# A change to a kernel

A Trainium2 kernel in raw Bass. Each change is traced through the code before it is run; then its result is given, and at the end why.

## The inputs

From the reference program:

~~~python
D_MODEL = 1024
BATCH = 1
SEQ = 512
DEPTH = 2
GRID_W = 64
CTX_LEN = 256
N_MIXERS = 3
CHUNK = 64
CONV_K = 3
Q_BLOCK = 128
ROPE_BASE = 10000.0
EPS = 1e-6
ADA_CHUNKS = 6
GDN_HEADS = 8
GDN_HEAD_K = 128
GDN_HEAD_V = 128
GDN_KW = GDN_HEADS * GDN_HEAD_K
GDN_VW = GDN_HEADS * GDN_HEAD_V
GDN_IN = 2 * GDN_KW + 2 * GDN_VW + 4 * GDN_HEADS
SSD_INNER = 2 * D_MODEL
SSD_HEAD_DIM = 64
SSD_HEADS = SSD_INNER // SSD_HEAD_DIM
SSD_GROUPS = 8
SSD_STATE = 128
SSD_GN = SSD_GROUPS * SSD_STATE
SSD_CONV_CH = SSD_INNER + 2 * SSD_GN
SSD_IN = SSD_INNER + SSD_CONV_CH + 2 * SSD_HEADS
MLA_HEADS = 16
MLA_NOPE = 64
MLA_ROPE = 32
MLA_V = 64
MLA_Q_RANK = 768
MLA_KV_RANK = 256
MLA_IN = MLA_Q_RANK + MLA_KV_RANK + MLA_ROPE
N_EXPERTS = 16
EXPERT_FF = 1024
EC_CAPACITY = 2
F32 = jnp.float32
FOX_HEADS = 8
FOX_HEAD_DIM = 64
FOX_WIDTH = FOX_HEADS * FOX_HEAD_DIM
POOL_WINDOWS = (2, 4, 8, 16)
POOL_GROUPS = len(POOL_WINDOWS)
POOL_WIDTH = D_MODEL - FOX_WIDTH
LRU_WIDTH = D_MODEL
def setup_inputs(seed=0):
    out = dict(first_inputs(seed))
    for name, value in second_inputs(seed + 1).items():
        if name != "x":
            out[name + "_2"] = value
    return out
def setup_inputs(seed=0):
    import zlib
    import numpy as np
    out = dict(_drawn_inputs(seed))
    spreads = {}
    factors = {'gdn_norm_g': 2.979,
     'ssd_conv_b': 3.357,
     'ssd_d': 3.058,
     'od_b_a_2': 58.953,
     'od_b_x_2': 25.003,
     'norm2_g': 2.932}
    for name, (base, spread) in spreads.items():
        noise = np.random.default_rng([zlib.crc32(name.encode()), seed]).standard_normal(out[name].shape)
        drawn = base * np.exp(spread * noise) if base else spread * noise
        out[name] = __import__('jax').numpy.asarray(drawn.astype(out[name].dtype))
    for name, factor in factors.items():
        out[name] = (out[name] * factor).astype(out[name].dtype)
    return out
~~~

## The kernel

This version passes the check below. Parts that the changes do not touch are left out, as marked.

~~~python
from contextlib import ExitStack, contextmanager
import numpy as np
import concourse.bass as bass
from concourse import mybir
F32 = mybir.dt.float32
U32 = mybir.dt.uint32
ALU = mybir.AluOpType
ACT = mybir.ActivationFunctionType
AX = mybir.AxisListType
P = 128
D = 1024
KT = D // P
HALF_K = KT // 2
NX, NC = 512, 256
T = NX + NC
TC, TX = NC // P, NX // P
TT = TC + TX
# ... lines 18 to 23 left out
NE, FF = 16, 1024
# ... lines 25 to 33 left out
TILES = P // GROUP
ORDER = (tuple(range(TT)), tuple(reversed(range(TC))) + tuple(reversed(range(TC, TT))))
class Marks:
    def __init__(self, sem, *names):
        self.sem, self.names = sem, names
# ... lines 39 to 43 left out
    def __init__(self, sem, steps):
        self.sem, self.steps = sem, steps
# ... lines 46 to 48 left out
    def __init__(self, nc, ctx, slots):
        self.slots = slots
        self.buf = ctx.enter_context(nc.sbuf_tensor("weight_ring", [P, slots, SLOT], F32))
        self.extra = None
        self.arrived = [nc.alloc_semaphore(name=f"weights_arrived_{s}") for s in range(2 * slots)]
        self.used = [nc.alloc_semaphore(name=f"weights_used_{s}") for s in range(2 * slots)]
        self.loads, self.index, self.issued = [], {}, 0
        self.slot, self.before, self.times, self.turn = [], [], [], []
        self.last, self.count, self.turns, self.wide, self.next = {}, {}, {}, 0, 0
    def plan(self, name, source, wide=False, slot=None):
# ... lines 59 to 74 left out
        self.last[slot] = n
# ... lines 76 to 81 left out
        slot, sources = self.slot[n], self.loads[n]
        if len(sources) == 1:
            return [self.part(slot, sources[0].shape)]
        _, a, b = sources[0].shape
# ... lines 86 to 89 left out
        sources = self.loads[n]
        if len(sources) == 1:
            return self.parts(n)[0]
        _, a, b = sources[0].shape
# ... lines 94 to 114 left out
class Core:
    def __init__(self, nc, ctx, dram):
        self.nc, self.ctx, self.dram = nc, ctx, dram
        self.bank = [ctx.enter_context(nc.psum_tensor(f"bank{i}", [P, 512], F32)) for i in range(8)]
        self.stages, self.buffers = 0, 0
    def sb(self, ctx, name, *shape):
        self.buffers += 1
        return ctx.enter_context(self.nc.sbuf_tensor(f"{name}_b{self.buffers}", [P, *shape], F32))
    @contextmanager
    def stage(self, *names):
        self.stages += 1
        sems = [self.nc.alloc_semaphore(name=f"{n}_s{self.stages}") for n in names]
# ... lines 127 to 141 left out
def constants(core):
    nc, ctx, dram = core.nc, core.ctx, core.dram
    core.ident = core.sb(ctx, "ident", P)
    core.ones = core.sb(ctx, "ones", P)
    core.tri = core.sb(ctx, "tri", 2, P)
    core.strict = core.sb(ctx, "strict", 2, P)
    core.level = core.sb(ctx, "level", len(LEVELS), P)
    core.iota = core.sb(ctx, "iota", 2 * CAPX)
    core.zero = core.sb(ctx, "zero", 1)
    core.eps = core.sb(ctx, "eps", 1)
    pieces, at = {}, 0
    for name, _ in VECTORS:
# ... lines 154 to 156 left out
    groups = -(-at // P)
    core.cols = core.sb(ctx, "cols", groups * P)
    core.col0 = {name: first for name, (first, _) in pieces.items()}
    width = {n: int(np.prod(dram[n].shape)) for n in HEADED}
    heads = core.sb(ctx, "heads", sum(width.values()))
    core.head, first = {}, 0
    for n in HEADED:
        core.head[n] = heads[:, first:first + width[n]]
        first += width[n]
    core.c2 = core.sb(ctx, "c2", KT, 2)
    copies = []
    for name, (first, n) in pieces.items():
        source, done = flat_rows(dram[name]), 0
# ... lines 170 to 174 left out
    with ExitStack() as own:
        rows = core.sb(own, "vector_rows", groups, P)
        with core.stage("rows_loaded", "rows_blank", "made", "turned", "copied") as (
                block, rows_loaded, rows_blank, made, turned, copied):
            @block.sync
            def _(sp):
# ... lines 181 to 183 left out
                for n in HEADED:
                    letters = " ".join("abcd"[:len(dram[n].shape)])
                    source = dram[n].rearrange(f"{letters} -> ({letters})")
# ... lines 187 to 189 left out
            def _(pool):
# ... lines 191 to 197 left out
                pool.iota(core.iota[:], [[1, 2 * CAPX]], base=0, channel_multiplier=0,
                          allow_small_or_imprecise_dtypes=True).then_inc(made, 1)
# ... lines 200 to 212 left out
                for n, s in enumerate(LEVELS):
                    view = core.level[:, n, :].rearrange("p (b s) -> p b s", s=2 * s)
                    last = pool.affine_select(out=view, in_=view, pattern=[[2 * s, P // (2 * s)], [0, 2 * s]],
                                              compare_op=ALU.is_ge, fill=0.0, base=2 * s - 1,
                                              channel_multiplier=-1)
# ... lines 218 to 241 left out
def columns(core, name, index=0, count=KT):
    first = core.col0[name] + index * count
    return core.cols[:, first:first + count]
# ... lines 245 to 250 left out
        last = pe.matmul(bank[group, :], core.c32[:, k, :], w[:, k, :], start=(k < TILES), stop=(k >= KT - TILES))
# ... lines 252 to 254 left out
        last = pe.matmul(target[:, 2 * c:2 * c + 2], rows[:, c * P:(c + 1) * P], core.ada_pick[:], start=True, stop=True)
# ... lines 256 to 265 left out
def ada(core, X):
    mod = core.mods[0]
    with ExitStack() as own, core.stage("moved", "m", "turned", "laid") as (block, moved, m, turned, laid):
        rows = core.sb(own, "ada_rows", ADA_FIRST, 512)
# ... lines 270 to 276 left out
        def _(pe):
            def turn(j):
# ... lines 279 to 306 left out
class Renorm:
# ... lines 308 to 310 left out
    def __init__(self, core, own, sems, groups, X, ready, bank, junk, xn=None, hT=None, factor=None, shift=None, M=None,
                 gain=None, residual=True, scalar_rows=(0,), free=None):
        names = (self.POST if M else ()) + (self.PRE if hT else ())
        self.sem = dict(zip(names, sems))
        self.core, self.groups, self.X, self.M, self.gain, self.residual = core, groups, X, M, gain, residual
        self.ready, self.bank, self.junk, self.xn, self.hT = ready, bank, junk, xn, hT
        self.factor, self.shift, self.scalar_rows, self.free = factor, shift, scalar_rows, free
        n = sum(len(g) for g in groups)
        self.ss, self.rms, self.inv = (core.sb(own, x, n) for x in ("sum_squares", "rms", "inverse_rms"))
        if M:
            self.post_ss, self.post_rms, self.post_inv = (core.sb(own, x, n) for x in (
                "post_squares", "post_rms", "post_inverse"))
        self.junked = 0
# ... lines 324 to 333 left out
    def square(self, act, source, sums, n, sem):
        if self.junked:
            act.wait_ge(*self.junked)
        act.activation(self.junk, source, ACT.Square, accum_out=sums[:, n:n + 1]).then_inc(sem, 1)
# ... lines 338 to 371 left out
    def wait_joined(self, engine, g, q):
        if not self.M:
            self.ready(engine, g, q)
        else:
            engine.wait_ge(self.sem["joined" if self.residual else "gained"], self.first(g) + q + 1)
# ... lines 377 to 407 left out
    def wait_scaled(self, engine, g, q):
        if q in self.scalar_rows:
            engine.wait_ge(self.sem["scaled_on_scalar"], self.on_scalar(g, q))
        else:
            engine.wait_ge(self.sem["scaled_on_vector"], self.on_vector(g, q))
    def turn(self, pe, g, after=None):
# ... lines 414 to 424 left out
    def move_on_scalar(self, act, g):
        for q, n, t in self.rows(g):
            act.wait_ge(self.sem["turned"], 2 * n + 1)
            for k in range(4):
                source, target = self.bank(g, q, 0)[:, k * P:(k + 1) * P], self.hT(t)[:, k, :]
# ... lines 430 to 448 left out
def norm_rows(core, X, groups, sources, hT, factor, shift, xn, last_load, gain_source=None, loaded_before=None):
    names = (Renorm.POST if gain_source is not None else ()) + Renorm.PRE
    G = len(groups)
    with ExitStack() as own, core.stage("gain_loaded", *[f"loaded{g}" for g in range(G)], *names) as (
            block, gain_loaded, *sems):
        loaded, sems = loaded_before or sems[:G], sems[G:]
# ... lines 455 to 461 stand in the diff
        @block.sync
        def _(sp):
            for g in range(G if sources else 0):
                for target, source in sources(g):
                    sp.dma_start(target, source).then_inc(loaded[g], 16)
            if gain is not None:
                sp.dma_start(gain[:], gain_source.partition_broadcast(P)).then_inc(gain_loaded, 16)
            core.ring.feed(sp, last_load)
# ... lines 470 to 481 left out
                if g:
                    steps.move_on_scalar(act, g - 1)
            steps.move_on_scalar(act, G - 1)
# ... lines 485 to 493 stand in the diff
                steps.scale_on_vector(dve, g)
                if g:
                    steps.move_on_vector(dve, g - 1)
            steps.move_on_vector(dve, G - 1)
        @block.tensor
        def _(pe):
            for g in range(G):
                steps.turn(pe, g, g - 2 if g >= 2 else None)
# ... lines 502 to 505 left out
def conv_project(core, hT, jobs, taps, bias, last_load, side=(), complete=False, skip=None, chain=None):
    nc = core.nc
    with ExitStack() as own, core.stage("projected", "padded", "convolved", "activated", "squared",
# ... lines 509 to 592 left out
        def _(act):
# ... lines 594 to 600 left out
            for n, (_, _, ch, kind, target) in enumerate(jobs):
# ... lines 602 to 612 left out
                act.activation(r[:, SEQ0 + 1 + half - NC:CV + 1], b[:, 0:half], ACT.Copy).then_inc(padded, 1)
# ... lines 614 to 685 left out
class Narrow:
    def __init__(self, core, own, n, tokens, banks):
        self.core, self.n = core, n
        self.lane = 32 if n <= 32 else 64
        self.tiles = P // self.lane
        self.runs = [(i * (tokens // len(banks)), (i + 1) * (tokens // len(banks))) for i in range(len(banks))]
        self.banks = [core.bank[b] for b in banks]
        self.pad = core.sb(own, "narrow_weight", KT, self.lane)
        self.pick = core.sb(own, "narrow_pick", n)
        self.parts = core.sb(own, "narrow_parts", tokens)
# ... lines 696 to 708 left out
        for (a, b), bank in zip(self.runs, self.banks):
# ... lines 710 to 715 left out
        for r, ((a, b), bank) in enumerate(zip(self.runs, self.banks)):
            dve.wait_ge(multiplied, r + 1)
            dve.tensor_copy(self.parts[:, a:b], bank[:, 0:b - a]).then_inc(copied, 1)
    def turn(self, pe, acc, copied):
# ... lines 720 to 724 left out
class Decays:
    def __init__(self, core, ctx, tag, heads):
        self.heads = heads
        self.step = core.sb(ctx, f"{tag}_step", TT, 2, heads)
        self.g = core.sb(ctx, f"{tag}_g", TT, 2, heads)
        self.cum = core.sb(ctx, f"{tag}_cum", TT, 2, heads)
        self.from_start = core.sb(ctx, f"{tag}_from_start", TT, 2, heads)
        self.to_end = core.sb(ctx, f"{tag}_to_end", TT, 2, heads)
        self.whole = core.sb(ctx, f"{tag}_whole", TT, 2, heads)
class DecayChain:
    NAMES = ("narrow_laid", "narrow_multiplied", "narrow_copied", "narrow_turned", "decay_on_vector",
             "decay_on_scalar", "decay_summed")
    def __init__(self, core, own, load, H, bias, a_log, dec, with_beta):
        n = 2 * H
        self.core, self.load, self.H, self.n, self.bias, self.a_log, self.dec = core, load, H, n, bias, a_log, dec
        self.with_beta = with_beta
        self.first = n if with_beta else 0
        width = self.first + n
        self.narrow = Narrow(core, own, width, T, (6, 7))
        self.x, self.ax, self.ex = (core.sb(own, name, TT, n) for name in ("gate_x", "gate_abs", "gate_exp"))
        self.a = core.sb(own, "gate_a", n)
        self.acc = core.bank[4][:, 0:TT * width].rearrange("p (t n) -> p t n", n=width)
        self.sums = core.bank[6][:, 0:TT * n].rearrange("p (t d h) -> p t d h", d=2, h=H)
        self.wholes = core.bank[7][:, 0:TT * n].rearrange("p (t n) -> p t n", n=n)
    def begin(self, sems):
        (self.laid, self.multiplied, self.copied, self.turned, self.on_vector, self.on_scalar, self.summed) = sems
# ... lines 751 to 756 left out
    def turn(self, pe):
# ... lines 758 to 779 left out
    def gates(self, dve):
# ... lines 781 to 818 left out
def delta_scan(core, qT, kT, V, O, dec, h0, last_load):
# ... lines 820 to 837 left out
    with ExitStack() as own, core.stage("pe_f", "pe_b", "dve_f", "dve_b", "act_f", "act_b", "pool_f", "pool_b",
# ... lines 839 to 853 left out
        U = core.sb(own, "d_u", 2, GQ, P)
# ... lines 855 to 863 left out
        S = core.sb(own, "d_state", 2, GQ, P)
# ... lines 865 to 1231 left out
def gemm_seven(core, src, groups, tiles, evac, last_load, T, on_scalar=False, tail=None, heads=None):
# ... lines 1233 to 1244 left out
        S = core.sb(own, "token_block_sums", 3, src.shape[1] // 2, half)
        C = core.sb(own, "product_parts", 2 if on_scalar else 1, 7, HN)
        first = core.sb(own, "first_product", 2, 1, HN)
# ... lines 1248 to 1252 left out
        steps = tail.steps(core, own, tail_sems, row_groups, rows_ready, tail_bank) if tail else None
# ... lines 1254 to 1491 left out
class JoinTail:
    def __init__(self, core, own, X, M, gain_source, hT=None, factor=None, out=None):
        self.core, self.X, self.M, self.gain_source, self.hT = core, X, M, gain_source, hT
        self.factor, self.out = factor, out
        self.gain = core.sb(own, "gain_row", D)
        self.junk = core.sb(own, "squares", D)
    def names(self):
        return ("gain_loaded", "rows_stored") + Renorm.POST + (Renorm.PRE if self.hT is not None else ())
    def steps(self, core, own, sems, groups, ready, bank):
        self.gain_loaded, self.rows_stored, *rest = sems
        hT = self.hT
# ... lines 1503 to 1505 left out
    def load(self, sp):
        sp.dma_start(self.gain[:], self.gain_source.partition_broadcast(P)).then_inc(self.gain_loaded, 16)
    def wait_rows(self, dve):
        pass
    def wait_loaded(self, dve):
        dve.wait_ge(self.gain_loaded, 16)
    def store(self, sp, steps, g):
        if self.out is not None:
            for q, n, t in steps.rows(g):
                sp.wait_ge(steps.sem["joined"], n + 1)
                sp.dma_start(self.out[:, t, :], self.X[:, t, :]).then_inc(self.rows_stored, 16)
    def end(self, sp, groups):
# ... lines 1518 to 1525 stand in the diff
        return self.X[:, t - self.first, :]
    def steps(self, core, own, sems, groups, ready, bank):
        self.rows_loaded, self.normed_stored, *self.rows_stored = sems[:5]
        self.groups = groups
        def free(engine, g, q):
            if self.in_place(g):
                engine.wait_ge(self.rows_stored[g], 32)
        return Renorm(core, own, sems[5:], groups, self.row, ready, bank, self.junk,
# ... lines 1534 to 1539 left out
    def load(self, sp):
        for t in range(self.first, TT):
            sp.dma_start(self.row(t), self.source(t)).then_inc(self.rows_loaded, 16)
    def wait_rows(self, dve):
        dve.wait_ge(self.rows_loaded, 16 * (TT - self.first))
    def store_rows(self, sp, steps, g):
        for q, n, t in steps.rows(g):
            steps.ready(sp, g, q)
            sp.dma_start(self.core.x_dram[t * P:(t + 1) * P, :], self.row(t)).then_inc(self.rows_stored[g], 16)
    def store_normed(self, sp, steps, g):
        for q, n, t in steps.rows(g):
# ... lines 1551 to 1563 stand in the diff
class Heads:
    NAMES = ("gate_spread", "gate_copied", "head_squared", "head_mean", "head_rooted", "head_inverse", "gated",
             "gated_turned", "turned_on_scalar", "turned_on_vector")
    def __init__(self, core, own, y, yT, gate, streams, first):
        self.core, self.y, self.yT, self.gate, self.streams, self.first = core, y, yT, gate, streams, first
        self.z = core.sb(own, "z_part", 4, 512)
        self.evacuated = 0
    def begin(self, own, sems, tiles, cols, moved, combined):
        (self.gate_spread, self.gate_copied, self.squared, self.mean, self.rooted, self.inverse, self.gated,
         self.turned, self.turned_on_scalar, self.turned_on_vector) = sems
        self.tiles, self.cols, self.moved, self.combined = tiles, cols, moved, combined
# ... lines 1575 to 1599 left out
    def turn(self, pe, v, side, banks):
# ... lines 1601 to 1614 left out
class DeltaHeads(Heads):
    def __init__(self, core, own, y, yT, gate):
        super().__init__(core, own, y, yT, gate, 2, 0)
        self.ss = core.sb(own, "head_sums", TT * GH)
        self.rms = core.sb(own, "head_rms", TT * GH)
        self.inv = core.sb(own, "head_inverse", TT * GH)
        self.junk = core.sb(own, "head_squares", GK)
# ... lines 1622 to 1648 left out
    def move_on_scalar(self, act, v, side, banks, rows=(0, 1)):
        for q, n, t in self.rows(v):
            if q in rows:
                act.wait_ge(self.turned, n + 1)
                act.activation(self.place(v, t), self.blocks(side, banks[q]), ACT.Copy,
                               scale=columns(self.core, "gdn_norm_g", 0, 1)).then_inc(self.turned_on_scalar, 1)
    def move_on_vector(self, dve, v, side, banks, rows=(0, 1)):
# ... lines 1656 to 1665 left out
class BlockHeads(Heads):
    def __init__(self, core, own, kept, y, yT, gate):
        super().__init__(core, own, y, yT, gate, 1, TC)
        self.parts = core.sb(own, "row_squares", TX, SI // 512)
        self.rms = core.sb(own, "row_rms", TX)
        self.inv = kept
        self.junk = core.sb(own, "row_junk", 512)
    def start_scalar(self, act, part):
        pass
    def on_scalar(self, act, v):
        j = self.cols[v]
        for q, n, t in self.rows(v):
# ... lines 1678 to 1680 left out
            act.activation(self.junk[:], self.y[:, t, j * 512:(j + 1) * 512], ACT.Square,
                           accum_out=self.parts[:, t, j:j + 1]).then_inc(self.squared, 1)
# ... lines 1683 to 1690 left out
    def move_on_scalar(self, act, v, side, banks, rows=(0, 1)):
# ... lines 1692 to 1698 left out
    def move_on_vector(self, dve, v, side, banks, rows=(0, 1)):
# ... lines 1700 to 1708 left out
    def end_vector(self, dve):
        dve.wait_ge(self.squared, 2 * len(self.tiles))
        dve.tensor_reduce(self.rms[:], self.parts[:], AX.X, ALU.add).then_inc(self.mean, 1)
# ... lines 1712 to 1722 left out
def add_gated(X, gate, tmp, width=512):
# ... lines 1724 to 1736 left out
def swiglu_up(core, hT, hid, T, loads, last_load):
# ... lines 1738 to 1740 left out
    for g, u, f0, tiles in loads:
        for name, part in ((g, "gate"), (u, "up")):
            units += [(name, part, f0 + c, c, c + 2 == tiles) for c in range(0, tiles, 2)]
    with ExitStack() as own, core.stage("token_sums", "weight_sums", "product", "combined", "activated", "stored",
# ... lines 1745 to 1747 left out
        S = core.sb(own, "swiglu_sums", 2, 4, HK, P)
        C = core.sb(own, "swiglu_parts", 2, 7, HN)
        first = core.sb(own, "swiglu_first", 2, 1, HN)
# ... lines 1751 to 1799 left out
        def _(dve):
# ... lines 1801 to 1811 left out
            def combine(u):
# ... lines 1813 to 1839 left out
                if part == "up":
                    gates = sum(units[n][1] == "gate" and units[n][2] <= f for n in range(u))
# ... lines 1842 to 1859 left out
def even_project(core, hT, QT, KT_, U, V, uT, nlf, last_load):
    groups, lead = len(WINDOWS), WINDOWS[-1]
    with ExitStack() as own, core.stage("projected", "moved", "made", "summed", "mixed", "counted", "gate_on_vector",
# ... lines 1863 to 1878 left out
        def _(pool):
            pool.memset(U[:, :, 0:lead], 0.0).then_inc(counted, 1)
            pool.iota(t1[:], [[1, NX]], base=1, channel_multiplier=0,
                      allow_small_or_imprecise_dtypes=True).then_inc(counted, 1)
# ... lines 1883 to 1965 left out
    pairs, parts = FH // 2, NX // FD
# ... lines 1967 to 2096 left out
def odd_mix(core, hT, raw, xr, gate, y, last_load):
    tiles = LD // P
# ... lines 2099 to 2235 left out
def route(core, hT, sets, layer, rows, row_parts, gates, gate, last_load):
    nt = sum(len(tiles) for tiles, _, _, _ in sets)
    used = sum(cap for _, cap, _, _ in sets)
    groups = used // GROUP
    with ExitStack() as own, core.stage("summed", "dve_done", "exped", "turned", "link", "back", "laid",
# ... lines 2241 to 2263 left out
        def _(pe):
# ... lines 2265 to 2268 left out
            narrow.turn(pe, acc, copied).then_inc(core.ring.used_up(name), 1)
# ... lines 2270 to 2292 left out
        def _(dve):
# ... lines 2294 to 2314 left out
            for tiles, cap, first, _ in sets:
                cols = slice(at, at + len(tiles) * P)
                source = affT[0:NE, cols]
                for n in range(cap // 8):
# ... lines 2319 to 2321 left out
                    if n < cap // 8 - 1:
                        target = left[0:NE, n % 2, cols]
                        linked(dve.match_replace(target, best[0:NE, eight], source, -1.0))
                        source = target
# ... lines 2326 to 2351 left out
COLS = D // TILES
EXPERT_PARTS = ("in0", "in1", "in2", "in3", "down0", "down1")
def expert_load(core, layer, expert, part):
    n = int(part[-1])
    if part[:-1] == "down":
        return by_k(core.dram["moe_w_down"][layer][expert], 0, D, n * 512, (n + 1) * 512)
    return tuple(by_k(core.dram[f"moe_w_{x}"][layer][expert], 0, FF, n * QUARTER_K * P, (n + 1) * QUARTER_K * P)
                 for x in ("gate", "up"))
def expert_order():
    order = []
    for e in range(NE + 1):
        if e < NE:
            order += [(e, part) for part in EXPERT_PARTS[:4]]
# ... lines 2365 to 2371 stand in the diff
    which_of = [which for which, _, cap in parts for _ in range(cap // GROUP)]
    target = core.x_dram.rearrange("t (c n) -> (t c) n", n=COLS)
# ... lines 2374 to 2382 stand in the diff
        sl = core.sb(own, "moe_silu", groups, COLS)
        hid = core.sb(own, "moe_hid", groups, COLS)
        hT = core.sb(own, "moe_hidT", groups, COLS // P, P)
# ... lines 2386 to 2391 stand in the diff
            return core.bank[(6, 7, 3)[g]][:, 0:COLS]
        @block.sync
        def _(sp):
            ring.feed(sp, last_load)
        @block.gpsimd
        def _(pool):
            def fetch(e):
                pool.indirect_dma_start(got[0:slots, e % 2, :], None, core.h_dram,
# ... lines 2400 to 2405 stand in the diff
                    fetch(n + 2)
                if n >= 2:
                    e = n - 2
                    pool.wait_ge(out_made, e + 1)
                    if e:
                        pool.wait_ge(added, 16 * groups * e)
                    for g in range(groups):
                        pool.indirect_dma_start(target, bass.IndirectOffsetOnAxis(row_parts[:, g, e:e + 1], 0),
                                                out[:, e % 2, g, :], None, compute_op=ALU.add).then_inc(added, 16)
            pool.wait_ge(added, 16 * groups * NE)
        @block.tensor
        def _(pe):
            def turn_tokens(e):
                pe.wait_ge(fetched[e % 2], 16 * (e // 2 + 1))
                if e >= 2:
                    pe.wait_ge(hidden_moved, e - 1)
# ... lines 2422 to 2429 stand in the diff
                    pe.wait_ge(tokens_moved, e + 1)
                    if e:
                        pe.wait_ge(hidden_made, e)
                name = f"moe{layer}_{e}_in{n}"
                ring.wait(pe, name)
                w = ring.view(name)
                for k in range(QUARTER_K):
                    kt = QUARTER_K * n + k
                    for g in range(groups):
                        for c in range(TILES):
                            last = pe.matmul(in_bank(g)[lanes[c], :], xs[:, e % 2, kt, g * GROUP:(g + 1) * GROUP],
                                             w[:, k, :, c * COLS:(c + 1) * COLS], start=(kt == 0),
                                             stop=(kt == KT - 1))
                last.then_inc(ring.used_up(name), 1)
            def turn_hidden(e):
# ... lines 2445 to 2448 left out
                for g in range(groups):
                    for b in range(per):
                        n = g * per + b
                        last = pe.transpose(turn[n // 4][:, (n % 4) * P:(n % 4 + 1) * P],
                                            hid[:, g, b * P:(b + 1) * P], core.ident[:])
                last.then_inc(hidden_turned, 1)
            def down(e):
                pe.wait_ge(hidden_moved, e + 1)
                if e:
                    pe.wait_ge(out_made, e)
                for n in range(2):
                    name = f"moe{layer}_{e}_down{n}"
                    ring.wait(pe, name)
                    w = ring.view(name)
                    for f in range(HALF_K):
                        ft = HALF_K * n + f
                        per = COLS // P
                        for g in range(groups):
                            for c in range(TILES):
                                last = pe.matmul(out_bank(g)[lanes[c], :], hT[:, g, ft % per, lanes[ft // per]],
# ... lines 2469 to 2486 stand in the diff
                ring.done(act, f"moe{layer}_{e}_in3")
                if e:
                    act.wait_ge(hidden_made, e)
                for g in range(groups):
                    last = act.activation(sl[:, g, :], in_bank(g)[:, 0:COLS], ACT.Silu)
                last.then_inc(activated, 1)
        @block.vector
        def _(dve):
            def move_tokens(e):
# ... lines 2496 to 2511 stand in the diff
                    last = dve.scalar_tensor_tensor(out=out[:, e % 2, g, :], in0=out_bank(g),
# ... lines 2513 to 2526 stand in the diff
                    dve.wait_ge(hidden_turned, e)
                for g in range(groups):
# ... lines 2529 to 2534 stand in the diff
                for b, bank in enumerate(turn):
                    some = range(b * 4, min(b * 4 + 4, groups * per))
                    if len(some):
                        last = dve.tensor_copy(
# ... lines 2539 to 2545 stand in the diff
    ACT_FRONT, DVE_FRONT = ["gap", "decay"], ["cbm", "w"]
    with ExitStack() as own, core.stage(
            "pe_front_f", "pe_front_b", "pe_y_f", "pe_y_b", "pe_back_f", "pe_back_b", "act_front_f", "act_front_b",
# ... lines 2549 to 2574 left out
        H = core.sb(own, "s_state", 2, HG, SR, SP_)
        bank = [[core.bank[4 * d + i] for i in range(4)] for d in (FWD, BWD)]
        units = [(s, g) for s in range(TT) for g in range(HG)]
        first = TC * HG
        def wait(engine, marks, u, name):
            engine.wait_ge(marks.sem, marks.at(u, name))
# ... lines 2581 to 2611 left out
        def _(pe):
# ... lines 2613 to 2623 left out
            for u, (s, g) in enumerate(units):
                f = u - first
                for d in (FWD, BWD):
# ... lines 2627 to 2631 left out
                    pe.transpose(bank[d][1][:, 0:P], BT[:, g, cols], core.ident[:]).then_inc(peb[d].sem, 1)
# ... lines 2633 to 2751 left out
    def columns_of(name, w, count, first=0, width=512):
# ... lines 2753 to 2774 left out
        for layer, j in SIDE_TILES[half][tiles]:
            ring.plan(f"ada{layer}_{j}", by_k(dram["ada_w"][layer], j * 512, (j + 1) * 512), slot=2)
    for half in range(2):
        for n, (part, tiles) in enumerate((("q", slice(0, 1)), ("k", slice(1, 5)), ("v", slice(5, None)))):
# ... lines 2779 to 2814 left out
def tile_cols(t, first=0):
    return slice((t - first) * P, (t - first + 1) * P)
def first_norm(core, own, source, last_load, X=None):
    hT = core.sb(own, "hT", KT, T)
    groups = [[t, t + 1] for t in range(0, TT, 2)]
    with ExitStack() as inner:
        before = core.input_loaded if X is not None else None
        X = core.sb(inner, "X", TT, D) if X is None else X
        xn = core.sb(inner, "xn", TT, D)
# ... lines 2824 to 2832 left out
def gdn_layer(core, kept):
    O = kept.rearrange("p (t h c) -> p t h c", t=TT, h=GH)
    with ExitStack() as own:
        hT = first_norm(core, own, None, f"ada0_{ADA_FIRST - 1}", kept.rearrange("p (t n) -> p t n", t=TT))
        with ExitStack() as scans:
# ... lines 2838 to 2840 left out
            taps, tiles = core.col0["gdn_conv_w"], 3 * GH
# ... lines 2842 to 2859 left out
        gate = core.sb(own, "gate", 2, D)
# ... lines 2861 to 2864 left out
        X = core.sb(own, "X", TT, D)
# ... lines 2866 to 2868 left out
                         kept.rearrange("p (k n) -> p k n", k=KT), core.sb(own, "squares", D)[:])
        gemm_seven(core, oT[:], [[(f"gdn_out{j}", KT)] for j in range(2)], range(TT),
                   add_gated(lambda t: X[:, t, :], gate, tmp), "gdn_out1", as_block_sums(hT[:]), tail=tail)
def ssd_layer(core, kept):
    Y = kept.rearrange("p (t h c) -> p t h c", t=TX, h=SH)
    with ExitStack() as own:
        hT = first_norm(core, own, lambda t: core.x_dram[t * P:(t + 1) * P, :], f"moe0_{NE - 1}_down1")
        with ExitStack() as scans:
            dec = Decays(core, scans, "ssd", SH)
            chain = ("ssd_dt", SH, core.head["ssd_dt_bias"], core.head["ssd_a_log"], dec, False)
            taps, tiles = core.col0["ssd_conv_w"], (SI + 2 * SG * SN) // P
# ... lines 2880 to 2903 left out
        inv = core.sb(own, "ssd_inverse", TX)
        gate = core.sb(own, "gate", 1, D)
        yT = core.sb(own, "ssd_yT", SI // P, NX)
        with ExitStack() as sums:
# ... lines 2908 to 2925 stand in the diff
    if nt == TT:
        sets.insert(0, (list(range(TC)), CAPC, CAPX, 0))
        parts.append((1, CAPX, CAPC))
    with ExitStack() as own:
        core.ring.extra = core.sb(own, "weight_ring_extra", core.ring.slots, SLOT)
        rows = own.enter_context(core.nc.sbuf_tensor(f"slot_rows_{layer}", [P, NE], U32))
        groups = sum(cap for _, cap, _, _ in sets) // GROUP
        row_parts = own.enter_context(core.nc.sbuf_tensor(f"slot_row_parts_{layer}", [P, groups, NE], U32))
# ... lines 2934 to 2940 stand in the diff
def swiglu_layer(core, X, M, hT, layer, following):
    with ExitStack() as own:
        hid = core.sb(own, "hidden", DFF // P, NX)
        n = -(-DFF // 512)
        loads = [(f"ffn{layer}_gate{j}", f"ffn{layer}_up{j}", 4 * j, min(4, DFF // P - 4 * j)) for j in range(n)]
        T = M[:].rearrange("p t n -> p (t n)").rearrange("p (i k n) -> p i k n", i=4, n=NX // 2)
        swiglu_up(core, hT, hid, T, loads, f"ffn{layer}_up{n - 1}")
        steps = -(-DFF // D)
        groups = [[(f"ffn{layer}_down{j}_{r}", min(KT, DFF // P - r * KT)) for r in range(steps)] for j in range(2)]
# ... lines 2950 to 2952 left out
def even_layer(core, X, M, hT, following):
    with ExitStack() as own:
        catT = core.sb(own, "mixedT", KT, NX)
        with ExitStack() as inner:
            QT = core.sb(inner, "qT", 4, NX)
            KTt = core.sb(inner, "kT", 4, NX)
            U = core.sb(inner, "u", len(WINDOWS), WINDOWS[-1] + NX)
# ... lines 2960 to 2966 left out
def odd_layer(core, X, M, hT, following):
    with ExitStack() as own:
        gate = core.sb(own, "lru_gate", KT, NX)
        raw = core.sb(own, "lru_raw", KT, 3 + NX)
        xr = core.sb(own, "lru_x", KT, NX)
        y = core.sb(own, "lru_y", KT, NX)
        odd_mix(core, hT, raw, xr, gate, y, "od_in1")
# ... lines 2974 to 2988 stand in the diff
        even_layer(core, X, M, hT, normed_by("ffn_pre_g_2", 0))
        swiglu_layer(core, X, M, hT, 0, normed_by("mix_pre_g_2", 1))
        odd_layer(core, X, M, hT, normed_by("ffn_pre_g_2", 1))
        swiglu_layer(core, X, M, hT, 1, {"out": token_major(out[0])})
def program(nc, dram, out):
    with ExitStack() as ctx:
        core = Core(nc, ctx, dram)
        core.ring = Ring(nc, ctx, 3)
        core.x_dram = nc.dram_tensor("residual", (T, D), F32, kind="Internal").ap()
        core.row_dram = nc.dram_tensor("decay_rows", ((TT - TC) * 2 * SH, P), F32, kind="Internal").ap()
        core.h_dram = nc.dram_tensor("normed", (T, D), F32, kind="Internal").ap()
# ... lines 3000 to 3002 left out
        with ExitStack() as first_layer:
# ... lines 3004 to 3006 left out
            with ExitStack() as conditioning:
                core.c32 = core.sb(conditioning, "c_padded", KT, GROUP)
                core.ada_pick = core.sb(conditioning, "ada_pick", 2)
                kept = core.sb(conditioning, "heads_out", TT * D)
                core.input_loaded = [nc.alloc_semaphore(name=f"input_rows_loaded_{g}") for g in range(TT // 2)]
                ada(core, kept[:].rearrange("p (t n) -> p t n", t=TT))
                gdn_layer(core, kept[:])
                moe_layer(core, 0, list(range(TT)), kept[:].rearrange("p (k n) -> p k n", k=KT))
        core.mod, core.factor = second
# ... lines 3016 to 3023 stand in the diff
          "ssd_norm_g", "ssd_w_out", "final_norm_g", "mix_pre_g_2", "mix_post_g_2", "ffn_pre_g_2",
          "ffn_post_g_2", "ffn_w_gate_2", "ffn_w_up_2", "ffn_w_down_2", "ev_w_in_2", "ev_b_f_2",
          "ev_pool_w_2", "ev_pool_scale_2", "ev_w_out_2", "od_w_in_2", "od_conv_w_2", "od_conv_b_2",
          "od_w_a_2", "od_b_a_2", "od_w_x_2", "od_b_x_2", "od_lam_2", "od_w_out_2"]
def kernel(**inputs):
# ... lines 3029 to 3032 left out
    for name in INPUTS:
        a = np.ascontiguousarray(inputs[name])
        arrays[f"in_{name}"] = a
        dram[name] = nc.dram_tensor(f"in_{name}", a.shape, F32, kind="ExternalInput").ap()
# ... lines 3037 to 3040 left out
~~~

## The check

Each version is built for the chip and then run in the instruction-level simulator with its race detector on. The run must end, and the outputs must be finite and agree with the reference within bounds. A version can fail by a data race, a semaphore race, a deadlock, NaN or inf, wrong values, a read of memory that it has not written, or a refusal by the build. The simulator fills memory that was never written with NaN and refuses most reads of bytes that still belong to an earlier tile.

## Change 1, to the kernel above

~~~diff
--- before.py
+++ after.py
@@ -455,7 +455,8 @@
         gain = core.sb(own, "gain_row", D) if gain_source is not None else None
         junk = core.sb(own, "squares", D)
         def ready(engine, g, q):
-            engine.wait_ge(loaded[g], 16 * len(groups[g]))
+            if sources or loaded_before:
+                engine.wait_ge(loaded[g], 16 * len(groups[g]))
         steps = Renorm(core, own, sems, groups, X, ready, lambda g, q, i: core.bank[4 * (g % 2) + 2 * q + i], junk[:],
                        xn, hT, factor, shift, X if gain is not None else None,
                        gain[:] if gain is not None else None, residual=False)
@@ -485,9 +486,10 @@
         @block.vector
         def _(dve):
             if gain is not None:
-                dve.wait_ge(gain_loaded, 16)
                 for g in range(G):
                     steps.post_inverse(dve, g)
+                    if g == 0:
+                        dve.wait_ge(gain_loaded, 16)
                     steps.join(dve, g)
             for g in range(G):
                 steps.pre_inverse(dve, g)
@@ -1518,8 +1520,9 @@
         if self.out is not None:
             sp.wait_ge(self.rows_stored, 16 * TX)
 class RouteTail:
-    def __init__(self, core, X, source, first, xn, hT, junk):
+    def __init__(self, core, X, source, first, xn, hT, junk, keep=False):
         self.core, self.X, self.source, self.first, self.xn, self.hT, self.junk = core, X, source, first, xn, hT, junk
+        self.keep = keep
     def names(self):
         return ("rows_loaded", "normed_stored", "rows_stored0", "rows_stored1", "rows_stored2") + Renorm.PRE
     def row(self, t):
@@ -1551,13 +1554,14 @@
             steps.wait_scaled(sp, g, q)
             sp.dma_start(self.core.h_dram[t * P:(t + 1) * P, :], steps.xn(g, q, t)).then_inc(self.normed_stored, 16)
     def store(self, sp, steps, g):
-        self.store_rows(sp, steps, g)
+        if not self.keep:
+            self.store_rows(sp, steps, g)
         if g:
             self.store_normed(sp, steps, g - 1)
         if g == len(steps.groups) - 1:
             self.store_normed(sp, steps, g)
     def end(self, sp, groups):
-        for g in range(groups):
+        for g in range(0 if self.keep else groups):
             sp.wait_ge(self.rows_stored[g], 32)
         sp.wait_ge(self.normed_stored, 32 * groups)
 LAG = 3
@@ -2365,7 +2369,7 @@
         if e:
             order += [(e - 1, part) for part in EXPERT_PARTS[4:]]
     return order
-def moe(core, layer, parts, rows, row_parts, gates, gate, last_load):
+def moe(core, layer, parts, rows, row_parts, gates, gate, last_load, X=None):
     ring = core.ring
     slots = sum(cap for _, _, cap in parts)
     groups = slots // GROUP
@@ -2374,9 +2378,9 @@
     lanes = [slice(c * GROUP, (c + 1) * GROUP) for c in range(TILES)]
     with ExitStack() as own, core.stage("fetched_even", "fetched_odd", "tokens_turned", "tokens_moved", "activated",
                                         "hidden_made", "hidden_turned", "hidden_moved", "out_made", "added",
-                                        "gates_laid") as (
+                                        "gates_laid", "numbered", "floated", "picked", "placed", "summed") as (
             block, fetched_even, fetched_odd, tokens_turned, tokens_moved, activated, hidden_made, hidden_turned,
-            hidden_moved, out_made, added, gates_laid):
+            hidden_moved, out_made, added, gates_laid, numbered, floated, picked, placed, summed):
         fetched = (fetched_even, fetched_odd)
         got = core.sb(own, "moe_tokens", 2, D)
         xs = core.sb(own, "xs", 2, KT, slots)
@@ -2386,6 +2390,17 @@
         out = core.sb(own, "moe_out", 2, groups, COLS)
         og = core.sb(own, "moe_out_gate", 2, COLS)
         turn = (core.bank[4], core.bank[5])
+        if X is not None:
+            token = core.sb(own, "token_row_parts", NX)
+            wanted = core.sb(own, "wanted_row_parts", groups, NE)
+            pick = core.sb(own, "pick", 2, groups, NX)
+        def place_bank(t, c):
+            if c == TILES - 1:
+                return core.bank[6 + t % 2][:, COLS:]
+            return core.bank[(2, 3, 5)[c]][:, (t % 2) * COLS:(t % 2 + 1) * COLS]
+        def turned_tokens(k):
+            bank, n = (turn[k // HALF_K], k % HALF_K) if X is None else (turn[0], k)
+            return bank[:, n * slots:(n + 1) * slots]
         def in_bank(g):
             return core.bank[g]
         def out_bank(g):
@@ -2400,6 +2415,14 @@
                                         bass.IndirectOffsetOnAxis(rows[0:slots, e:e + 1], 0)).then_inc(fetched[e % 2], 16)
             fetch(0)
             fetch(1)
+            if X is not None:
+                for c in range(TILES):
+                    pool.iota(token[lanes[c], :], [[TILES, NX]], base=NC * TILES + c, channel_multiplier=0,
+                              allow_small_or_imprecise_dtypes=True).then_inc(numbered, 1)
+                for e in range(2, NE):
+                    pool.wait_ge(tokens_turned, e - 1)
+                    fetch(e)
+                return
             for n in range(NE + 2):
                 if n + 2 < NE:
                     pool.wait_ge(tokens_turned, n + 1)
@@ -2422,8 +2445,7 @@
                 elif e:
                     pe.wait_ge(tokens_moved, e)
                 for k in range(KT):
-                    last = pe.transpose(turn[k // HALF_K][:, (k % HALF_K) * slots:(k % HALF_K + 1) * slots],
-                                        got[0:slots, e % 2, k * P:(k + 1) * P], core.ident[0:slots, 0:slots])
+                    last = pe.transpose(turned_tokens(k), got[0:slots, e % 2, k * P:(k + 1) * P], core.ident[0:slots, 0:slots])
                 last.then_inc(tokens_turned, 1)
             def gate_up(e, n):
                 if n == 0:
@@ -2469,18 +2491,37 @@
                                                  w[:, f, c * COLS:(c + 1) * COLS], start=(ft == 0),
                                                  stop=(ft == KT - 1))
                     last.then_inc(ring.used_up(name), 1)
+            def place_rows(e, t):
+                n = TX * e + t
+                if t == 0:
+                    pe.wait_ge(out_made, e + 1)
+                    pe.wait_ge(picked, e + 1)
+                if n >= 2:
+                    pe.wait_ge(summed, TILES * (n - 1))
+                for g in range(groups):
+                    for c in range(TILES):
+                        last = pe.matmul(place_bank(t, c), pick[lanes[c], e % 2, g, t * P:(t + 1) * P],
+                                         out[lanes[c], e % 2, g, :], start=(g == 0), stop=(g == groups - 1))
+                        if g == groups - 1:
+                            last.then_inc(placed, 1)
             turn_tokens(0)
             for e in range(NE):
-                gate_up(e, 0)
-                gate_up(e, 1)
-                if e + 1 < NE:
-                    turn_tokens(e + 1)
-                gate_up(e, 2)
-                gate_up(e, 3)
+                for n in range(4):
+                    if X is not None and e >= 2:
+                        place_rows(e - 2, n)
+                    gate_up(e, n)
+                    if n == 1 and e + 1 < NE:
+                        turn_tokens(e + 1)
                 if e:
                     down(e - 1)
                 turn_hidden(e)
+            if X is not None:
+                for t in range(TX):
+                    place_rows(NE - 2, t)
             down(NE - 1)
+            if X is not None:
+                for t in range(TX):
+                    place_rows(NE - 1, t)
         @block.scalar
         def _(act):
             for e in range(NE):
@@ -2496,16 +2537,18 @@
                 dve.wait_ge(tokens_turned, e + 1)
                 for k in range(KT):
                     for which, first, cap in parts:
-                        here = (k % HALF_K) * slots + first
                         last = dve.tensor_scalar(xs[:, e % 2, k, first:first + cap],
-                                                 turn[k // HALF_K][:, here:here + cap],
+                                                 turned_tokens(k)[:, first:first + cap],
                                                  core.factor[:, 1, k, which:which + 1],
                                                  core.mod[:, 3 * KT + k, which:which + 1], ALU.mult, ALU.add)
                 last.then_inc(tokens_moved, 1)
             def store_out(e):
                 ring.done(dve, f"moe{layer}_{e}_down1")
                 if e >= 2:
-                    dve.wait_ge(added, 16 * groups * (e - 1))
+                    if X is None:
+                        dve.wait_ge(added, 16 * groups * (e - 1))
+                    else:
+                        dve.wait_ge(placed, TILES * TX * (e - 1))
                 if e == 0:
                     dve.wait_ge(gates_laid, 1)
                 for g in range(groups):
@@ -2513,14 +2556,39 @@
                                                     scalar=gates[:, g, e:e + 1], in1=og[:, which_of[g], :],
                                                     op0=ALU.mult, op1=ALU.mult)
                 last.then_inc(out_made, 1)
+            def pick_tokens(e):
+                if e == 0:
+                    dve.wait_ge(numbered, TILES)
+                    dve.wait_ge(floated, 1)
+                if e >= 2:
+                    dve.wait_ge(placed, TILES * TX * (e - 1))
+                for g in range(groups):
+                    last = dve.tensor_scalar(pick[:, e % 2, g, :], token[:], wanted[:, g, e:e + 1], None, ALU.is_equal)
+                last.then_inc(picked, 1)
+            def add_rows(e, t):
+                n = TILES * (TX * e + t)
+                for c in range(TILES):
+                    x = X[:, t, c * COLS:(c + 1) * COLS]
+                    dve.wait_ge(placed, n + c + 1)
+                    if e:
+                        dve.wait_ge(summed, n + c + 1 - TILES * TX)
+                    dve.tensor_tensor(x, x, place_bank(t, c), ALU.add).then_inc(summed, 1)
+            if X is not None:
+                dve.tensor_copy(wanted[:], row_parts[:]).then_inc(floated, 1)
             for which in sorted(set(which_of)):
                 for c in range(TILES):
                     last = dve.tensor_copy(og[lanes[c], which, :], gate[lanes[c], which, c * COLS:(c + 1) * COLS])
             last.then_inc(gates_laid, 1)
             move_tokens(0)
             for e in range(NE):
+                if X is not None and e >= 2:
+                    add_rows(e - 2, 0)
+                    add_rows(e - 2, 1)
                 if e + 1 < NE:
                     move_tokens(e + 1)
+                if X is not None and e >= 2:
+                    add_rows(e - 2, 2)
+                    add_rows(e - 2, 3)
                 ring.done(dve, f"moe{layer}_{e}_in3")
                 dve.wait_ge(activated, e + 1)
                 if e:
@@ -2529,6 +2597,8 @@
                     last = dve.tensor_tensor(hid[:, g, :], sl[:, g, :], in_bank(g)[:, COLS:2 * COLS], ALU.mult)
                 last.then_inc(hidden_made, 1)
                 if e:
+                    if X is not None:
+                        pick_tokens(e - 1)
                     store_out(e - 1)
                 dve.wait_ge(hidden_turned, e + 1)
                 per = COLS // P
@@ -2539,7 +2609,14 @@
                             hT[:].rearrange("p g b c -> p (g b c)")[:, some[0] * P:(some[-1] + 1) * P],
                             bank[:, 0:len(some) * P])
                 last.then_inc(hidden_moved, 1)
+            if X is not None:
+                for t in range(TX):
+                    add_rows(NE - 2, t)
+                pick_tokens(NE - 1)
             store_out(NE - 1)
+            if X is not None:
+                for t in range(TX):
+                    add_rows(NE - 1, t)
 HG = SG // 2
 def ssd_scan(core, BT, CT, XS, Y, dec, g0, last_load):
     PE_BACK, POOL_BACK, DVE_OUT = ["bturn", "state"], ["te", "fade"], ["within", "scaled", "out"]
@@ -2908,18 +2985,18 @@
             heads = BlockHeads(core, sums, inv[:], kept.rearrange("p (t n) -> p t n", t=TX), yT[:], gate[:])
             gemm_seven(core, hT[:, :, NC:], [[(f"ssd_z{j}", KT)] for j in range(SI // 512)], range(TC, TT),
                        heads.evacuate, "ssd_z3", block_sums(core, sums), on_scalar=True, heads=heads)
-        X = core.sb(own, "X", TX, D)
+        X = kept[:, TX * D:].rearrange("p (t n) -> p t n", t=TX)
+        xn = core.sb(own, "xn", TX, D)
         tmp = core.sb(own, "gated", 512)
         groups = [[(f"ssd_out{j}_{n}", KT) for n in range(SI // D)] for j in range(2)]
-        xn = kept[:, TX * D:].rearrange("p (t n) -> p t n", t=TX)
         squares = hT[:].rearrange("p k n -> p (k n)")[:, 4 * HALF_K * 256:4 * HALF_K * 256 + D]
         tail = RouteTail(core, X, lambda t: core.x_dram[t * P:(t + 1) * P, :], TC, lambda g, q, t: xn[:, t - TC, :],
-                         kept[:, 0:TX * D].rearrange("p (k n) -> p k n", k=KT), squares)
+                         kept[:, 0:TX * D].rearrange("p (k n) -> p k n", k=KT), squares, keep=True)
         gemm_seven(core, yT[:], groups, range(TC, TT), add_scaled(lambda t: X[:, t - TC, :], gate, inv, tmp), "ssd_out1_1",
                    as_block_sums(hT[:]), tail=tail)
 def token_major(x):
     return x.rearrange("(t p) n -> p t n", p=P)
-def moe_layer(core, layer, tiles, hT):
+def moe_layer(core, layer, tiles, hT, X=None):
     nt = len(tiles)
     sets = [(list(range(TC, TT)), CAPX, 0, NC)]
     parts = [(0, 0, CAPX)]
@@ -2934,7 +3011,7 @@
         gates = core.sb(own, "slot_gates", groups, NE)
         gate = core.sb(own, "gate", 2, D)
         route(core, hT, sets, layer, rows, row_parts, gates, gate, f"router{layer}")
-        moe(core, layer, parts, rows, row_parts, gates, gate, f"moe{layer}_{NE - 1}_down1")
+        moe(core, layer, parts, rows, row_parts, gates, gate, f"moe{layer}_{NE - 1}_down1", X)
         core.ring.extra = None
 def copy_parts(M):
     return lambda dve, linked, j, r, t, part: dve.tensor_copy(M[:, t, j * 512:(j + 1) * 512], part)
@@ -2974,15 +3051,12 @@
         tail = JoinTail(core, own, X, M, core.dram["mix_post_g_2"][1], **following)
         gemm_seven(core, y[:], [[(f"od_out{j}", KT)] for j in range(2)], range(TX), copy_parts(M), "od_out1",
                    as_block_sums(hT[:]), tail=tail)
-def second_part(core, out):
+def second_part(core, out, X, hT):
     with ExitStack() as own:
-        X = core.sb(own, "X", TX, D)
         M = core.sb(own, "mixed", TX, D)
-        hT = core.sb(own, "hT", KT, NX)
         groups = [[t, t + 1] for t in range(0, TX, 2)]
         norm_rows(core, lambda t: X[:, t, :], groups,
-                  lambda g: [(X[:, t, :], core.x_dram[NC + t * P:NC + (t + 1) * P, :]) for t in groups[g]],
-                  lambda t: hT[:, :, tile_cols(t)], lambda t: columns(core, "mix_pre_g_2", 0), None,
+                  None, lambda t: hT[:, :, tile_cols(t)], lambda t: columns(core, "mix_pre_g_2", 0), None,
                   lambda g, q, t: M[:, t, :], f"moe1_{NE - 1}_down1", core.dram["final_norm_g"])
         def normed_by(name, layer):
             return {"hT": hT, "factor": columns(core, name, layer)}
@@ -3016,8 +3090,10 @@
         with ExitStack() as second_layer:
             kept = core.sb(second_layer, "heads_out", TX * SI)
             ssd_layer(core, kept[:])
-            moe_layer(core, 1, list(range(TC, TT)), kept[:, 0:TX * D].rearrange("p (k n) -> p k n", k=KT))
-        second_part(core, out)
+            X = kept[:, TX * D:].rearrange("p (t n) -> p t n", t=TX)
+            hT = kept[:, 0:TX * D].rearrange("p (k n) -> p k n", k=KT)
+            moe_layer(core, 1, list(range(TC, TT)), hT, X)
+            second_part(core, out, X, hT)
 INPUTS = ["x", "c", "ctx", "c_ctx", "ada_w", "ada_b", "norm1_g", "norm2_g", "router_w", "moe_w_gate",
           "moe_w_up", "moe_w_down", "gdn_w_in", "gdn_conv_w", "gdn_a_log", "gdn_dt_bias", "gdn_norm_g",
           "gdn_w_out", "ssd_w_in", "ssd_conv_w", "ssd_conv_b", "ssd_a_log", "ssd_dt_bias", "ssd_d",
~~~

### Trace

1. Hunks in order.
- `norm_rows`: `ready` waits on `loaded[g]` only if rows were loaded. The `gain_loaded` wait moves behind `post_inverse(dve, 0)`.
- `RouteTail`: `keep` drops `store_rows` and the `rows_stored` waits.
- `moe`: optional `X`, semaphores `numbered`, `floated`, `picked`, `placed`, `summed`, and buffers `token`, `wanted`, `pick`. `place_bank` uses banks 2, 3, 5 and 6/7, and token turning shrinks to bank 4.
- Pool: iotas, fetches only, then return.
- PE: `place_rows`. DVE: `pick_tokens`, `add_rows`, and `store_out` waits on `placed`.
- `ssd_layer`: `X` moves to the upper half of `kept`, `xn` gets its own buffer. `second_part` takes `X` and `hT` from `kept`.

2. Shapes in layer 1. The capacity is 512*2/16 = 64, so `slots` = 64. With four lanes of 32 partitions, TILES = 4, COLS = 256, groups = 2, TX = 4. Inputs use banks 0 and 1, outputs banks 6 and 7 columns 0:256. Eight token transposes of 64 columns fill bank 4 exactly. Hidden turning has groups*per = 4 blocks, so `turn[n // 4]` is bank 4 only, and banks 2, 3 and 5 are free.

3. Are the indices right? `target` is the `(t c) n` view, so row parts are 4*token + c with the context offset. The iota gives 4*256 + c + 4n on `lanes[c]`, which matches. The largest value, 3071, is exact in fp32. `wanted` is the fp32 copy of `row_parts`. A comparison gives 0 or 1, and K = 32 slots per lane times `out[lanes[c]]` gives the 256 columns of part c for 128 tokens. All of `pick` and `out` is written before reading, so no NaN multiplies a zero.

4. `placed` counts. Each `place_rows` adds 4, each expert 16. `store_out(e)` and `pick_tokens(e)` wait for 16*(e-1), meaning experts 0..e-2, which frees slot e%2. For e = 2 that is 16, expert 0 complete. `place_rows(e, 0)` waits for `out_made` and `picked` at e+1. `add_rows` waits for n+c+1, the increment of exactly that c in the g = 1 pass.

5. `summed` counts. Place number n waits for 4*(n-1), so place n-2 is fully added. TX is even, so parity of n equals parity of t and the same half of the same bank is protected. The read-modify-write of X waits for n+c+1-16, which is the same part's add one expert earlier. That closes the DVE same-engine read-after-write.

6. Can it deadlock? Iteration 2: PE `place_rows(0,0)` needs `out_made` 1, from `store_out(0)` in DVE iteration 1, which needs `down(0)` in PE iteration 1. Then place 1 (no wait on adds), `turn_tokens(3)`, place 2 needing summed 4, place 3 needing 8. DVE does add 0, add 1, `move_tokens(3)`, add 2, add 3, so every request is earlier in its producer's stream. A middle trip, e = 8: `place_rows(6,0)` has n = 24 and needs 92, i.e. through place 22, added in DVE iteration 7.

7. The end. PE places expert 14 after `turn_hidden(15)`; DVE has already issued `store_out(14)` in iteration 15. DVE adds 14, picks 15 (placed 224) and reaches `store_out(15)`; PE runs `down(15)`, which needs `out_made` 15 and `hidden_moved` 16. Then it places 15 and DVE adds. No cycle.

8. Accumulation flags. In `place_rows` each c has its own bank (2, 3, 5, 6 or 7), so start at g = 0 cannot clear an open neighbour. `down` and placing share banks 6 and 7, but on PE each closes before the other starts. The next placement after `down(e-1)` waits for `out_made` e, so its result has been read. Different row tiles never target one bank within placing: bank 2 is always lane 0, bank 3 lane 1, bank 5 lane 2.

9. Do PE and DVE meet in one bank? Place n+1 may write bank 2 columns 256:512 while the add of n reads 0:256. `down(e-1)` may also write bank 6 columns 0:256 without a wait on the t = 2 add that reads 256:512. The bytes are disjoint; no semaphore orders the bank. The Trainium skill's PSUM page says simultaneous access to one bank and quadrant by two engines collides even at disjoint columns.

10. How near are they in time? In the main loop, `gate_up` separates successive placements by sixteen 512-column fp32 matmuls. In the tail they are back to back: after c = 0 is placed, three more 256-column fp32 matmuls into other banks precede the next write to bank 2, against one 256-column add. For c = 3 the bank alternates. `down(15)` writes bank 6 with four matmuls before bank 7, where the t = 3 add reads. Overlap is avoided if DVE keeps pace, though no wait forces it. This stays the open risk.

11. Pool. The fetch of e waits for `tokens_turned` e-1, the same bound as before. Four iotas give `numbered` 4, and DVE waits for all 4. No DMA into DRAM remains for `added`.

12. `keep`. `free` waits on `rows_stored[g]` for 32 only if `in_place(g)`. That definition is left out. Here `xn` is a buffer separate from X both before and after, so an in-place answer would be odd; no verdict rests on it.

13. Residual placement. `kept` held head outputs, consumed into `yT` by the earlier stage; X rows load only in the next stage, into columns TX*D onward. The tail's transposed output goes to the lower half, disjoint. Later `x_dram` reads of these rows are gone: `second_part` passes None, and `ready` then waits on nothing. X was last written in the previous stage. Gain is first needed by `join(0)`, behind the moved wait.

14. Space. The MoE stage gains 2048 + 128 + 8192 bytes per partition. The weight ring with its extra is about 96 KiB, `kept` 32 KiB, the MoE buffers and gate about 32 KiB, leaving clear room for constants. In `second_part`, 32 KiB of `kept` replaces two buffers of 16 KiB.

15. Operands. Pool touches SBUF only; each add has one PSUM input; lane starts are 0, 32, 64, 96; the stationary is 32 by 128, the moving 256 wide. All legal.

16. Weighing. Counts, indices and order close. The riskiest new access is DVE reading one half of banks 2, 3, 5, 6 or 7 while PE may write the other half. `pe.wait_ge(summed, TILES * (n - 1))` protects the bytes, and matmul spacing is expected to keep the bank accesses apart. The forecast is a pass, with a bank conflict as the main alternative.

Verdict before the run: it passes the check (chance of passing: 70 in 100).

### Result

The version failed with a data race.

~~~text
PsumBankConflict: PSUM bank conflict (core 0): PE WRITE(bank2) and the earlier DVE READ(bank2) both use PSUM bank 2, partitions 0-31, and nothing orders them: the earlier instruction is DVE instruction #2425 and engine PE is only synchronized with DVE instructions through #2423.
Prior Instruction I-25825 : DVE TensorTensor wait:S[placed_s20]>=1 out=[dt.float32@heads_out_b138_set+4096:[[8192, 128], [1, 256]]] in=[dt.float32@heads_out_b138_set+4096:[[8192, 128], [1, 256]], dt.float32@bank2_set:[[512, 128], [1, 256]]] op=AluOpType.add  update:S[summed_s20]++1
Current Instruction I-22914 :  PE Matmult out=[dt.float32@bank2_set+256:[[512, 128], [1, 256]]] in=[dt.float32@moe_out_b233_set:[[1024, 32], [1, 256]], dt.float32@pick_b237_set+128:[[2048, 32], [1, 128]]] start_tensor_calc=True stop_tensor_calc=False tile_size=(32, 128) tile_position=(0, 0) 
~~~

## Trying a fix

Step 9 found this: DVE #2425 is the first add reading `bank2` 0:256, and the PE Matmult writes `bank2`+256 for t = 1. Repair: each placement must wait for all previous adds, and `down` for the `bank6`/`bank7` adds.

~~~diff
--- before.py
+++ after.py
@@ -2479,4 +2479,6 @@
                 if e:
                     pe.wait_ge(out_made, e)
+                    if X is not None:
+                        pe.wait_ge(summed, TILES * TX * e)
                 for n in range(2):
                     name = f"moe{layer}_{e}_down{n}"
@@ -2497,6 +2499,6 @@
                     pe.wait_ge(out_made, e + 1)
                     pe.wait_ge(picked, e + 1)
-                if n >= 2:
-                    pe.wait_ge(summed, TILES * (n - 1))
+                if n:
+                    pe.wait_ge(summed, TILES * n)
                 for g in range(groups):
                     for c in range(TILES):
~~~

Placement n starts after 4*n adds, so no placement bank is still being read; `down(e)` waits for 16*e, every add of the expert before it. Each awaited add precedes, in DVE order, anything that needs the waiting PE work: place 3 needs add 2 behind `move_tokens(3)`, whose `turn_tokens(3)` is already issued. Deadlock therefore looks unlikely. The remaining risk is a fault after this point, in later experts or `second_part`. Chance of passing: 85 in 100.

The patched version passed the check.

The run confirms that the detector finds no unordered pair left; the patched version was not run on a chip. The patch cures the fault. A narrower wait would do than "each placement must wait for all previous adds": part c needs `TILES * (n - 1) + c + 1`, and c = 3 less, since its bank alternates. Given up is the overlap of placement n with the adds of n-1. No run tested the wait in `down` alone.

## Why change 1 failed

The deciding rule, in the Trainium skill's PSUM page, is ordering by bank and quadrant, not by bytes. Before the change, the adds went to DRAM by indirect DMA, DVE read banks 6 and 7 only in `store_out`, and the `out_made` wait in `down` ordered that. The skill says the chip does not arbitrate: overlapping accesses raise `PSUM_COLLISION` and colliding reads mostly get wrong data. Whether they overlap depends on timing.

The trace in hindsight. Step 10 went wrong. Step 9 had the exact pair and "no semaphore orders the bank". Step 10 then put matmul spacing in place of an order ("Overlap is avoided if DVE keeps pace, though no wait forces it"), and step 16 forecast a pass on it.

The detector reports accesses that nothing orders, so an estimate of duration could not close it. With n = 1, `if n >= 2` skips the wait altogether, on every schedule. Step 5 proved the bytes safe and was right only about bytes.

Step 9's second place, `down(e-1)` writing bank 6 during the t = 2 add, is also unordered in the failing version: the last placement before it waits only through t = 1 of that expert. The message does not reach it, and the patched version closes it with the wait in `down`. The recounted semaphore values in steps 4, 6 and 7 hold for the version that they trace.

To carry over. When PE writes a PSUM bank and quadrant that another engine also reads or writes, as when output is double-buffered in the two halves of one bank, check that each such pair of accesses is ordered, one way or the other, wherever in the bank the bytes lie. Disjoint columns and expected matmul spacing supply no order.
